# Layer stack with retention, neighbourhood attention and gated feed-forward blocks

A Trainium2 kernel in Tile, and a series of changes to it. Each change is traced through the code, then its result is given.

The kernel keeps the latent activations in eight `x` tiles and the context in `xcx`, and runs mixing and feed-forward layers over them, with most matmul operands split into a high and a low float32r part and multiplied by `mm3`. `Weights` streams slabs by DMA into `wr`, splits them into `wh` and `wl` slots, and counts the live ones against `nparts`. Normalisations are Python generators such as `ln_chain` and `rms_chain`, whose steps are written between the matmul jobs of the neighbouring layer through `adv` and `finish`. `first_jobs` starts a layer on the first 256 columns while the chain for the other half is still being written. Tile derives the waits between engines from the written order of reads and writes, and slots of each tag pass on when the last reader of the earlier tile is done.

## The inputs

The reference program's inputs, by name, type and shape:

~~~text
x: float32 [1, 512, 1024]
ffn1_pre_g: float32 [1, 1024]
ffn1_w_gu: float32 [1, 1024, 5632]
ffn1_w_down: float32 [1, 2816, 1024]
ffn1_post_g: float32 [1, 1024]
mix_pre_g: float32 [1, 1024]
w_in: float32 [1, 1024, 1792]
conv_w: float32 [1, 4, 512]
conv_b: float32 [1, 512]
w_rg: float32 [1, 8, 64, 64]
b_rg: float32 [1, 512]
w_ig: float32 [1, 8, 64, 64]
b_ig: float32 [1, 512]
lru_lambda: float32 [1, 512]
sinks: float32 [1, 8]
g_lru_out: float32 [1, 512]
g_attn_out: float32 [1, 512]
w_o: float32 [1, 1024, 1024]
mix_post_g: float32 [1, 1024]
ffn2_pre_g: float32 [1, 1024]
ffn2_w_gu: float32 [1, 1024, 5632]
ffn2_w_down: float32 [1, 2816, 1024]
ffn2_post_g: float32 [1, 1024]
c_2: float32 [1, 1024]
ctx_2: float32 [1, 256, 1024]
c_ctx_2: float32 [1024]
ada_w_2: float32 [2, 1024, 6144]
ada_b_2: float32 [2, 6144]
ln_g_2: float32 [2, 2, 1024]
ln_b_2: float32 [2, 2, 1024]
ffn_w13_2: float32 [2, 1024, 5632]
ffn_w2_2: float32 [2, 2816, 1024]
ret_w_in_2: float32 [1024, 6144]
ret_decay_2: float32 [2, 4]
ret_w_out_2: float32 [2048, 1024]
na_w_qkv_2: float32 [1024, 3072]
na_rpb_2: float32 [16, 15, 31]
na_w_out_2: float32 [1024, 1024]
mla_w_down_2: float32 [1024, 800]
mla_q_norm_2: float32 [512]
mla_kv_norm_2: float32 [256]
mla_w_uq_2: float32 [512, 1536]
mla_w_ukv_2: float32 [256, 2048]
mla_w_out_2: float32 [1024, 1024]
hg_w_in_2: float32 [1024, 5120]
hg_lower_bounds_2: float32 [2, 1024]
hg_norm_g_2: float32 [128]
hg_w_out_2: float32 [1024, 1024]
~~~

## The kernel

This version passes the check below. Parts that the changes do not touch are left out, as marked.

~~~python
import numpy as np
from contextlib import ExitStack
import concourse.bass as bass
import concourse.tile as tile
from concourse import mybir
from concourse.masks import make_identity
F = mybir.dt.float32
R = mybir.dt.float32r
AF = mybir.ActivationFunctionType
OP = mybir.AluOpType
AX = mybir.AxisListType
PSUM = bass.MemoryType.PSUM
P = 128
KT = 8
T = 512
TC = 256
NF = 22
RMS_EPS = 1e-6
LN_EPS = 1e-5
ALPHA = 4 ** 0.25
NEG = -1e30
CH_A = ((0, 9), (9, 18), (18, 22))
CH_B = ((0, 5), (5, 10), (10, 15), (15, 19), (19, 22))
LATE = 2
ALL = slice(0, T)
HALVES = (slice(0, 256), slice(256, 512))
BAND0 = (0, 8, 24, 32)
STOP = None
URGENT = 300
def f32(ap):
    return ap.bitcast(F)
def parts(nk):
    n = -(-nk // 4)
    per = -(-nk // n)
    return [(i, min(i + per, nk)) for i in range(0, nk, per)]
class Weights:
    def __init__(self, tc, pool, specs, nraw, nparts, ahead):
        self.nc, self.pool, self.specs = tc.nc, pool, specs
        self.nraw, self.nparts, self.ahead = nraw, nparts, ahead
        self.i = self.nd = self.ns = self.live = 0
        self.raw, self.parts = {}, {}
        self.hook = self.slot = None
    def load(self, upto):
        while self.nd < min(upto, len(self.specs)):
            ap = self.specs[self.nd][1]
            n = ap.shape[1]
            t = self.pool.tile([P, 512], F, tag="wr", name=f"wr{self.nd}", bufs=self.nraw)
            self.nc.sync.dma_start(out=t[:, :n], in_=ap)
            self.raw[self.nd] = t
            self.nd += 1
    def split(self, upto):
        while self.ns < min(upto, len(self.specs)):
            tag, ap, held = self.specs[self.ns]
            if not held and self.live == self.nparts:
                break
            n = ap.shape[1]
# ... lines 57 to 60 left out
            else:
                h = self.pool.tile([P, 512], R, tag="wh", name=f"wh{self.ns}", bufs=self.nparts)
                l = self.pool.tile([P, 512], R, tag="wl", name=f"wl{self.ns}", bufs=self.nparts)
# ... lines 64 to 69 left out
    def pump(self):
        self.split(self.i + self.ahead)
        self.load(self.ns + self.nraw)
    def many(self, tag, n):
        i = self.i
        assert all(self.specs[i + j][0] == tag for j in range(n)), (self.specs[i][0], tag)
        self.split(i + n)
        self.i += n
        self.pump()
        if self.hook is not None:
            self.hook()
        return [self.parts.pop(i + j) for j in range(n)]
    def done(self, n):
        self.live -= n
def body(tc, d, out, vcol):
# ... lines 85 to 87 left out
    def spool(name, **kw):
        g = tc.tile_pool(name=name, bufs=1, reuse_waits="tile", **kw)
        p = g.__enter__()
        open_pools.append(g)
        return p
    def close():
        open_pools.pop().__exit__(None, None, None)
    specs = []
    def slabs(tag, ap, held=False):
        for i in range(ap.shape[0]):
            specs.append((tag, ap[i], held))
    def ffn_specs(name, chunks):
        for c, (f0, f1) in enumerate(chunks):
            for f in range(f0, f1):
                slabs("gu", d[name + "_gu"][f], f == 2 and chunks is CH_A)
            for m in range(8):
                ap = d[f"{name}_dn{c}"][m]
                for k0, k1 in parts(f1 - f0):
                    specs.append(("dn", ap[:, k0 * P : k1 * P], c == len(chunks) - 1))
        for f in range(NF - LATE, NF):
            slabs("gu", d[name + "_gu"][f])
# ... lines 109 to 145 left out
    W = Weights(tc, base, specs, 4, 9, 4)
    def pmm():
        return psm.tile([P, 512], F, tag="mm", name="mm", bufs=4)
    def psmall():
        return psm.tile([P, 512], F, tag="sm", name="sm", bufs=2)
    def pax():
        return psm.tile([P, 512], F, tag="ax", name="ax", bufs=2)
    def t2(w=512):
        return base.tile([P, 512], F, tag="t2", name="t2", bufs=5)[:, :w]
    def tiny(n=8, tag="tiny", bufs=8):
        return base.tile([P, 16], F, tag=tag, name=tag, bufs=bufs)[:, :n]
    vec = base.tile([P, d["vec"].shape[1]], F, name="vec")
    ident = base.tile([P, P], F, name="ident")
    ones = base.tile([P, P], F, name="ones")
    mean_w = base.tile([P, P], F, name="mean_w")
    mhalf = base.tile([P, 4], F, name="mhalf")
    mlat = base.tile([P, 2, 48], F, name="mlat")
    mctx = base.tile([P, 2, 48], F, name="mctx")
    def v(name, k=0, n=1):
        return vec[:, vcol[name] + k : vcol[name] + k + n]
    x = [base.tile([P, T], F, name=f"x{k}") for k in range(KT)]
    aH = [base.tile([P, T], R, name=f"aH{k}") for k in range(KT)]
    aL = [base.tile([P, T], R, name=f"aL{k}") for k in range(KT)]
    acc = base.tile([P, T], F, name="acc")
    acc2 = base.tile([P, T], F, name="acc2")
    accc = base.tile([P, TC], F, name="accc")
    rpre = base.tile([P, T], F, name="rpre")
    def yc(k, shape=(P, T), dt=F):
        return base.tile(list(shape), dt, tag=f"yc{k}", name=f"yc{k}")
    def mm3(ps, wh, wl, xh, xl, start, stop):
        pe.matmul(ps, wh, xh, start=start, stop=False)
        pe.matmul(ps, wh, xl, start=False, stop=False)
        pe.matmul(ps, wl, xh, start=False, stop=stop)
    def job(ps, ws, xh, xl, cs, per=4, done=0):
        nk = len(xh)
        for k in range(nk):
            wh, wl = ws[k // per]
            ks = slice((k % per) * P, (k % per + 1) * P)
            mm3(ps, wh[:, ks], wl[:, ks], xh[k][:, cs], xl[k][:, cs], k == 0, k == nk - 1)
        W.done(done)
    def skewed(n, *stages):
        for s in range(n + len(stages) - 1):
            for i in range(len(stages) - 1, -1, -1):
                if 0 <= s - i < n:
                    stages[i](s - i)
            yield
    def split(h, l, src):
        act.copy(h, src)
        dve.tensor_tensor(out=l, in0=src, in1=f32(h), op=OP.subtract)
    def mul(o, a, b):
        dve.tensor_tensor(out=o, in0=a, in1=b, op=OP.mult)
    def add(o, a, b, e=None):
        (e or dve).tensor_tensor(out=o, in0=a, in1=b, op=OP.add)
    def sub(o, a, b):
        dve.tensor_tensor(out=o, in0=a, in1=b, op=OP.subtract)
    def stt(o, a, s, b, op0, op1, e=None):
        (e or dve).scalar_tensor_tensor(out=o, in0=a, scalar=s, in1=b, op0=op0, op1=op1)
    def stat(a, w, n, eps, factor, res):
        nt = w // P
        yield
        with tc.high_priority(URGENT):
            ps = psmall()
            for j in range(nt):
                for i, p in enumerate(a):
                    pe.matmul(ps[:, j : j + 1], p[:, j * P : (j + 1) * P], ones[:, 0:1], start=i == 0, stop=i == len(a) - 1)
            s = tiny(4)
            dve.tensor_scalar(out=s[:, :nt], in0=ps[:, :nt], scalar1=1.0 / n, scalar2=eps, op0=OP.mult, op1=OP.add)
            r = tiny(4)
            pool.tensor_tensor(out=r[:, :nt], in0=s[:, :nt], in1=mhalf[:, :nt], op=OP.pow)
            dg = base.tile([P, 512], F, tag="dg", name="dg", bufs=1)
            for j in range(nt):
                dve.tensor_scalar(out=dg[:, j * P : (j + 1) * P], in0=ident[:], scalar1=r[:, j : j + 1], scalar2=factor, op0=OP.mult, op1=OP.mult)
        yield
        with tc.high_priority(URGENT):
            pb = psmall()
            pe.matmul(pb[:, :w], ones[:], dg[:, :w], start=True, stop=True)
        res.append(pb[:, :w])
    def adv(ch, n=1):
        for _ in range(n):
            next(ch, None)
    def chained(*gs):
        for g in gs:
            yield from g
    def finish(ch):
        for _ in ch:
            pass
    def both(cs):
        return acc[:, cs], acc2[:, cs]
    def sq_acc(a, src, m):
        if m < 2:
            act.activation(out=a[m], in_=src, func=AF.Square)
        else:
            s = t2(src.shape[-1])
            act.activation(out=s, in_=src, func=AF.Square)
            add(a[m % 2], a[m % 2], s, dve if m % 2 else pool)
    def pre(cs, g):
        def high(m):
            act.activation(out=aH[m][:, cs], in_=x[m][:, cs], func=AF.Copy, scale=v(g, m))
        def low(m):
            stt(aL[m][:, cs], x[m][:, cs], v(g, m), f32(aH[m][:, cs]), OP.mult, OP.subtract)
            sq_acc(both(cs), x[m][:, cs], m)
        return high, low
    def rms_chain(cs, y, gpost, factor, after, tail):
        res = []
        w = cs.stop - cs.start
        yield from stat(both(cs), w, 1024, RMS_EPS, factor, res)
        def update(m):
            t = t2(w)
            stt(t, y[m][:, cs], v(gpost, m), res[0], OP.mult, OP.mult)
            add(x[m][:, cs], x[m][:, cs], t)
        yield from skewed(KT, update, *after)
        yield from tail(cs)
    def rpre_tail(cs):
        res = []
        yield from stat(both(cs), cs.stop - cs.start, 1024, RMS_EPS, 1.0, res)
        act.copy(rpre[:, cs], res[0])
    def no_tail(cs):
        return
        yield
    def ln_chain(z, a, oh, ol, w, scale, shift, xs, xb):
        yield
        with tc.high_priority(URGENT):
            pm = psmall()
            for i in range(2):
                pe.matmul(pm[:, :w], mean_w[:], a[i], start=i == 0, stop=i == 1)
        for m in range(KT):
            sub(z[m], z[m], pm[:, :w])
            sq_acc(a, z[m], m)
            if m % 2:
                yield
        res = []
        yield from stat(a, w, 1024, LN_EPS, 1.0, res)
        tt = {}
        def scaled(m):
            mul(z[m], z[m], res[0])
            if oh is not None:
                t = tt[m] = t2(w)
                act.activation(out=t, in_=z[m], func=AF.Identity, scale=scale(m), bias=shift(m))
                act.copy(oh[m], t)
            if xs is not None:
                pool.tensor_scalar(out=z[m], in0=z[m], scalar1=xs(m), scalar2=xb(m), op0=OP.mult, op1=OP.add)
        def low(m):
            if oh is not None:
                sub(ol[m], tt.pop(m), f32(oh[m]))
        yield from skewed(KT, scaled, low)
    def view(ts, cs):
        return [t[:, cs] for t in ts]
    def first_jobs(tag, n, chain, ctx_ops=None, ctx_n=0, ctx_chain=None, ctx_last=False):
        wss, pss, cts = [], [], []
        def ctx_jobs():
            if ctx_chain is not None:
                finish(ctx_chain)
            for j in range(n - ctx_n, n):
                if len(cts) % 2 == 0:
                    pc = pax()
                ct = pc[:, (len(cts) % 2) * 256 : (len(cts) % 2 + 1) * 256]
                cts.append(ct)
                job(ct, wss[j], ctx_ops[0], ctx_ops[1], slice(0, TC))
                if chain is not None:
                    adv(chain)
        for j in range(n):
            ps = pmm() if j < 4 else pax()
            ws = W.many(tag, 2)
            wss.append(ws)
            pss.append(ps)
            job(ps[:, HALVES[0]], ws, aH, aL, HALVES[0])
            if ctx_chain is not None and not ctx_last:
                adv(ctx_chain, 2)
            if chain is not None:
                adv(chain)
        if ctx_ops is not None and not ctx_last:
            ctx_jobs()
        if chain is not None:
            finish(chain)
        cs = HALVES[1]
        for k in range(KT):
            for ws, ps in zip(wss, pss):
                wh, wl = ws[k // 4]
                ks = slice((k % 4) * P, (k % 4 + 1) * P)
                mm3(ps[:, cs], wh[:, ks], wl[:, ks], aH[k][:, cs], aL[k][:, cs], k == 0, k == KT - 1)
        if ctx_last:
            ctx_jobs()
        W.done(2 * min(n, 4))
        return pss, cts
    def ffn(chain, chunks, use_r, evac, chain_of, n_first=6, ctx=None, ctx_chain=None, ctx_chain_of=None):
        n_last = chunks[-1][1] - chunks[-1][0]
        nh = max(max(b - a for a, b in chunks) + 1, 8 + n_last)
        nhc = max(b - a for a, b in chunks) + 1
        fs = spool("ffn")
        def h_slot(_=None):
            return tuple(fs.tile([P, T], R, tag=n, name=n, bufs=nh) for n in ("hH", "hL"))
        W.slot = h_slot
        def e2(w=512):
            return fs.tile([P, 512], F, tag="e2", name="e2", bufs=3)[:, :w]
        def act_h(g, u, cs, hh, hl):
            w = g.shape[-1]
            h, s = e2(w), e2(w)
            if use_r and cs is not None:
                t, s2 = t2(w), t2(w)
                mul(t, g, rpre[:, cs])
                act.activation(out=s, in_=t, func=AF.Silu)
                pool.tensor_tensor(out=s2, in0=s, in1=rpre[:, cs], op=OP.mult)
                mul(h, s2, u)
            else:
                act.activation(out=s, in_=g, func=AF.Silu)
                mul(h, s, u)
            split(hh, hl, h)
        n_last = chunks[-1][1] - chunks[-1][0]
        pend, pendc = first_jobs("gu", n_first, chain, ctx, n_first if ctx is not None else 0, ctx_chain)
        for c, (f0, f1) in enumerate(chunks):
            hs, hc = [], []
            for f in range(f0, f1):
                cs = HALVES[0] if f >= NF - LATE else ALL
                gu, guc = [], []
                if ctx is not None and not pendc:
                    pc = pax()
                for i in range(2):
# ... lines 363 to 367 left out
                    ps = pmm()
                    ws = W.many("gu", 2)
                    job(ps[:, cs], ws, aH, aL, cs, done=0 if ctx is not None else 2)
                    gu.append(ps)
                    if ctx is not None:
                        ct = pc[:, i * 256 : (i + 1) * 256]
                        job(ct, ws, ctx[0], ctx[1], slice(0, TC), done=2)
                        guc.append(ct)
                hh, hl = h_slot()
                act_h(gu[0][:, cs], gu[1][:, cs], cs, hh[:, cs], hl[:, cs])
                hs.append((hh, hl))
                if ctx is not None:
                    hh = fs.tile([P, TC], R, tag="hcH", name="hcH", bufs=nhc)
                    hl = fs.tile([P, TC], R, tag="hcL", name="hcL", bufs=nhc)
                    act_h(guc[0], guc[1], None, hh[:], hl[:])
                    hc.append((hh, hl))
            nk = f1 - f0
            ns, per = len(parts(nk)), parts(nk)[0][1]
            H, L = [a for a, _ in hs], [a for _, a in hs]
            Hc, Lc = [a for a, _ in hc], [a for _, a in hc]
            last = c == len(chunks) - 1
            wss = []
            chain1 = None
            for cs in HALVES if last else (ALL,):
                w = cs.stop - cs.start
                if chain1 is not None:
                    for f in range(NF - LATE, NF):
                        gu = []
                        for i in range(2):
                            ps = pmm()
                            job(ps[:, cs], W.many("gu", 2), aH, aL, cs, done=2)
                            gu.append(ps[:, cs])
                            adv(chain1, 3)
                        act_h(gu[0], gu[1], cs, *(t[:, cs] for t in hs[f - f0]))
                for m in range(8):
                    if len(wss) < 8:
                        wss.append(W.many("dn", ns))
                    else:
                        W.pump()
                    ps = pmm()
                    with_c = ctx is not None and cs.start == 0
                    job(ps[:, :w], wss[m], H, L, cs, per, done=ns if not (last or with_c) else 0)
                    with tc.high_priority(URGENT if last else 0):
                        evac(m, cs, ps[:, :w], c)
                    if with_c:
                        ct = pax()[:, :TC]
                        job(ct, wss[m], Hc, Lc, slice(0, TC), per, done=0 if last else ns)
                        with tc.high_priority(URGENT if last else 0):
                            evac(m, None, ct, c)
                    if chain1 is not None:
                        adv(chain1, 2)
                if last and chain1 is None:
                    chain1 = chain_of(cs)
                    if ctx is not None:
                        chain1 = chained(chain1, ctx_chain_of())
            if last:
                finish(chain1)
                close()
                return chain_of(HALVES[1])
    def post_evac(y, nc_last):
        def evac(m, cs, ps, c):
            if c == 0:
                act.copy(y[m][:, cs], ps)
            else:
                add(y[m][:, cs], y[m][:, cs], ps)
            if c == nc_last:
                sq_acc(both(cs), y[m][:, cs], m)
        return evac
    def vec_ops():
        n = [0]
        def new(w=8):
            n[0] += 1
            return base.tile([P, w], F, name=f"c{n[0]}")
        return new
    newv = vec_ops()
    def ada_work(todo):
        ap = spool("ada")
        cl = ap.tile([P, 1024], F, name="cl")
        cc = ap.tile([P, 1024], F, name="cc")
# ... lines 447 to 451 left out
        def load(n):
            if n < len(todo):
                l, i = todo[n]
                tiles[n] = ap.tile([P, 1024], F, tag="ad", name="ad", bufs=2)
                nc.sync.dma_start(out=tiles[n][:], in_=d["ada"][l, i])
        def gen():
            load(0)
            yield
            for n, (l, i) in enumerate(todo):
                load(n + 1)
                t = tiles.pop(n)
                for c, m in ((cl, mlat), (cc, mctx)):
                    if m is mctx and l == 1 and i >= 16:
                        continue
                    junk = ap.tile([P, 1024], F, tag="junk", name="junk", bufs=1)
                    dve.scalar_tensor_tensor(out=junk[:], in0=t[:], scalar=1.0, in1=c[:], op0=OP.mult, op1=OP.mult, accum_out=m[:, l, i : i + 1])
                    yield
        return gen()
    def hook_of(g, every):
        def hook():
            for _ in range(every):
                next(g, None)
        return hook
# ... lines 475 to 491 left out
    def start_chain():
        for cs in HALVES:
            yield from rpre_tail(cs)
# ... lines 495 to 502 left out
    def dump(ts):
        for k in range(KT):
            nc.sync.dma_start(out=out[k], in_=ts[k][:])
        while open_pools:
            close()
# ... lines 508 to 511 left out
    mask = mx.tile([P, 1, 256], F, name="mask")
    nc.scalar.dma_start(out=mask[:, 0, :], in_=d["mask"])
    sink = mx.tile([P, 8], F, name="sink")
# ... lines 515 to 531 left out
    s8 = mx.tile([P, 4], F, name="s8")
    stt(s8[:], la[4], -16.0, la[5], OP.mult, OP.add)
    s16 = mx.tile([P, 4], F, name="s16")
    dve.tensor_scalar(out=s16[:], in0=s8[:], scalar1=2.0, scalar2=None, op0=OP.mult)
    xc, rg, ig = [[t[:, c] for c in range(4)] for t in (mx.tile([P, 4, T], F, tag=n, name=n) for n in "XRI")]
    for c in range(4):
        xp = mx.tile([P, 516], F, tag="xp", name="xp", bufs=2)
# ... lines 539 to 544 left out
    kH = mx.tile([P, 640], R, name="kH")
    kL = mx.tile([P, 640], R, name="kL")
    pool.memset(f32(kH[:, 0:128]), 0.0)
    pool.memset(f32(kL[:, 0:128]), 0.0)
    vH = [mx.tile([P, 4, P], R, name=f"vH{i}") for i in range(2)]
    vL = [mx.tile([P, 4, P], R, name=f"vL{i}") for i in range(2)]
# ... lines 551 to 553 left out
    def win():
        ps = pmm()
        job(ps[:], W.many("win", 2), aH, aL, ALL, done=2)
        return ps
# ... lines 558 to 582 left out
    for c in range(4):
        h = mx.tile([P, T], R, tag="ptH", name="xcH", bufs=4)
        l = mx.tile([P, T], R, tag="ptL", name="xcL", bufs=4)
# ... lines 586 to 615 left out
    S = mx.tile([P, 4, T], F, tag="R", name="S").rearrange("p a (b c) -> p (a b) c", b=2)
    yat = mx.tile([P, 4, T], F, tag="I", name="yat")
    atsq = [mx.tile([P, T], F, name=f"atsq{i}") for i in range(2)]
    for n in range(4):
# ... lines 620 to 647 left out
        for kt in kts:
            for i in range(2):
# ... lines 650 to 652 left out
                h = mx.tile([P, T], R, tag="ptH", name="ptH", bufs=4)
                l = mx.tile([P, T], R, tag="ptL", name="ptL", bufs=4)
# ... lines 655 to 668 left out
    r_at = mx.tile([P, T], F, name="r_at")
# ... lines 670 to 673 left out
    big = [mx.tile([P, 4, T], R, tag=n, name="wo" + n) for n in "RX"]
    slots = [(t[:, 2 * i], t[:, 2 * i + 1]) for t in big for i in range(2)]
    slots += [tuple(mx.tile([P, T], R, tag=n, name=n, bufs=4) for n in ("ptH", "ptL")) for _ in range(4)]
# ... lines 677 to 717 left out
    def mod(tile_, l, i):
        return lambda m: tile_[:, l, 8 * i + m : 8 * i + m + 1]
# ... lines 720 to 724 left out
    def modulate_in(cs):
        tt = {}
        def high(m):
            a = tt[m] = t2(cs.stop - cs.start)
            dve.tensor_scalar(out=a, in0=x[m][:, cs], scalar1=mod(mlat, 0, 1)(m), scalar2=mod(mlat, 0, 0)(m), op0=OP.mult, op1=OP.add)
            act.copy(aH[m][:, cs], a)
            act.activation(out=x[m][:, cs], in_=x[m][:, cs], func=AF.Copy, scale=ALPHA)
        def low(m):
            sub(aL[m][:, cs], tt.pop(m), f32(aH[m][:, cs]))
        return high, low
# ... lines 735 to 744 left out
    xcx = [l0.tile([P, TC], F, name=f"xc{k}") for k in range(KT)]
# ... lines 746 to 754 left out
    def joined(mt, l, i, lm, scale_i, shift_i):
        g, b = v("ln_g", 16 * l + 8 * i, 8), v("ln_b", 16 * l + 8 * i, 8)
        s1, sh = mt[:, lm, 8 * scale_i : 8 * scale_i + 8], mt[:, lm, 8 * shift_i : 8 * shift_i + 8]
        a, c = newv(), newv()
        mul(a[:], g, s1)
        mul(c[:], b, s1)
        add(c[:], c[:], sh)
        return (lambda m: a[:, m : m + 1]), (lambda m: c[:, m : m + 1])
    def resid(l, i):
        a, c = newv(), newv()
        dve.tensor_scalar(out=a[:], in0=v("ln_g", 16 * l + 8 * i, 8), scalar1=ALPHA, scalar2=None, op0=OP.mult)
        dve.tensor_scalar(out=c[:], in0=v("ln_b", 16 * l + 8 * i, 8), scalar1=ALPHA, scalar2=None, op0=OP.mult)
        return (lambda m: a[:, m : m + 1]), (lambda m: c[:, m : m + 1])
# ... lines 768 to 772 left out
    cH, cL = [], []
    def ctx_in():
        for k in range(KT):
            t = yc(k, (P, 2, TC), R)
            cH.append(t[:, 0])
            cL.append(t[:, 1])
        for k in range(KT):
            a = t2(TC)
            dve.tensor_scalar(out=a, in0=xcx[k][:], scalar1=mod(mctx, 0, 1)(k), scalar2=mod(mctx, 0, 0)(k), op0=OP.mult, op1=OP.add)
            split(cH[k], cL[k], a)
            pool.tensor_scalar(out=xcx[k][:], in0=xcx[k][:], scalar1=ALPHA, scalar2=None, op0=OP.mult)
        yield
    CS = slice(0, TC)
    def sum_acc(a, z, m):
        e, o = (dve if m % 2 else pool), a[m % 2]
        if m >= 2:
            add(o, z(m - 2) if m < 4 else o, z(m), e)
    def both_c():
        return accc[:], rpre[:, CS]
    def res_evac(gl, gc, n_last):
        def evac(m, cs, ps, c):
            zs = (lambda i: xcx[i][:]) if cs is None else (lambda i: x[i][:, cs])
            z = zs(m)
            g = (gc if cs is None else gl)(m)
            stt(z, ps, g, z, OP.mult, OP.add)
            if c == n_last:
                sum_acc(both_c() if cs is None else both(cs), zs, m)
        return evac
    def ln_lat(cs, j, r):
        return ln_chain(view(x, cs), both(cs), view(aH, cs), view(aL, cs), cs.stop - cs.start, *j, *r)
    def ln_ctx(j, r):
        return ln_chain([t[:] for t in xcx], both_c(), cH, cL, TC, *j, *r)
    pss, cts = first_jobs("rqk", 4, ch, (cH, cL), 4, ctx_in(), True)
    rp = spool("ret")
    lg = rp.tile([P, 8], F, name="lg")
    nlg = rp.tile([P, 8], F, name="nlg")
    cb = rp.tile([P, 8], F, name="cb")
    nc.scalar.dma_start(out=nlg[:], in_=d["decay"].broadcast_to([P, 8]))
    act.activation(out=nlg[:], in_=nlg[:], func=AF.Exp)
    dve.tensor_scalar(out=lg[:], in0=nlg[:], scalar1=-1.0, scalar2=None, op0=OP.mult)
    evac_mix = res_evac(mod(mlat, 0, 2), mod(mctx, 0, 2), 1)
    def ret_out(h, yH, yL, ycH, ycL):
        for m in range(8):
            ws = W.many("ro", 1)
            ps = pmm()
            job(ps[:], ws, yH, yL, ALL)
            evac_mix(m, ALL, ps[:], 0)
            ct = pax()[:, :TC]
            job(ct, ws, ycH, ycL, CS, done=1)
            evac_mix(m, None, ct, 0)
    prev = None
    for h in range(4):
        if h:
            pss, cts = [], []
            for m in range(4):
                ws = W.many("rqk", 2)
                ps = pmm()
                job(ps[:], ws, aH, aL, ALL)
                pss.append(ps)
                if m % 2 == 0:
                    pc = pax()
                ct = pc[:, (m % 2) * TC : (m % 2 + 1) * TC]
                job(ct, ws, cH, cL, CS, done=2)
                cts.append(ct)
        rope = rp.tile([P, 2, T], F, tag="C", name="rope")
        nc.sync.dma_start(out=rope[:], in_=d["rope"])
        qk = []
        for n in range(2):
            p1, p2 = pss[2 * n : 2 * n + 2]
            if n == 0:
                oh = [rp.tile([P, T], R, tag=f"q{i}H", name="qH") for i in range(2)]
                ol = [rp.tile([P, T], R, tag=f"q{i}L", name="qL") for i in range(2)]
                oc = [rp.tile([P, 2, TC], R, tag=f"qc{i}", name="qc") for i in range(2)]
                hl = [(oh[i][:], ol[i][:]) for i in range(2)]
                hc = [(oc[i][:, 0], oc[i][:, 1]) for i in range(2)]
            else:
                oh = [rp.tile([P, T + TC], R, tag=f"k{i}H", name="kH") for i in range(2)]
                ol = [rp.tile([P, T + TC], R, tag=f"k{i}L", name="kL") for i in range(2)]
# ... lines 851 to 877 left out
        G = rp.tile([P, 896], F, tag="G", name="G")
        g2 = rp.tile([P, 2, T], F, tag="C", name="g2").rearrange("p a b -> p (a b)")[:, :896]
# ... lines 880 to 885 left out
        C = rp.tile([P, 2, T], F, tag="C", name="C")
# ... lines 887 to 897 left out
        for s, ps in enumerate(pvs):
            hh = rp.tile([P, 512], R, tag=f"v{s}H", name="vH")
            ll = rp.tile([P, 512], R, tag=f"v{s}L", name="vL")
# ... lines 901 to 903 left out
        def scores(s, qs, w):
            ps = pax()
            for i in range(2):
                mm3(ps[:, :w], kh[i][:, s * P : (s + 1) * P], kl[i][:, s * P : (s + 1) * P], *qs[i], i == 0, i == 1)
            return ps[:, :w]
        def weigh(ps, D):
            w = ps.shape[-1]
            t = t2(w)
            stt(t, ps, 1.0 / 16, D, OP.mult, OP.mult)
            hh = rp.tile([P, T], R, tag="attH", name="attH", bufs=2)[:, :w]
            ll = rp.tile([P, T], R, tag="attL", name="attL", bufs=2)[:, :w]
            split(hh, ll, t)
            return hh, ll
        pys = [pmm() for _ in range(4)]
        ps = scores(0, ql, T)
        for s in range(6):
            D = G[:, 384 - 128 * s : 896 - 128 * s] if s < 4 else C[:, s - 4]
# ... lines 921 to 928 left out
        yr = [rp.tile([P, T], F, tag=f"q{j // 2}{'HL'[j % 2]}", name="yr") for j in range(4)]
# ... lines 930 to 937 left out
        yrc = [rp.tile([P, 2, TC], F, tag=f"qc{i}", name="yrc") for i in range(2)]
# ... lines 939 to 945 left out
        rl = rp.tile([P, 2, T], F, tag="C", name="rl")
        yH, yL, ycH, ycL = [], [], [], []
        for j in range(4):
# ... lines 949 to 960 left out
            hh = rp.tile([P, T], R, tag=f"v{j}H", name="yH")
            ll = rp.tile([P, T], R, tag=f"v{j}L", name="yL")
# ... lines 963 to 969 left out
            if j % 2 == 0:
                tt = [rp.tile([P, 2, TC], R, tag=f"v{4 + j // 2}{'HL'[i]}", name="ycx") for i in range(2)]
# ... lines 972 to 980 left out
        if h == 2:
            def slot(n):
                i = n - first_o
                if i < 2:
                    return tuple(rp.tile([P, T + TC], R, tag=f"k{i}{c}", name="wo") for c in "HL")
                if i < 4:
                    return tuple(rp.tile([P, T], R, tag=f"att{c}", name="wo", bufs=2) for c in "HL")
                if i < 6:
                    return tuple(rp.tile([P, T], R, tag=f"q{i - 4}{c}", name="wo") for c in "HL")
                if i == 6:
                    t = rp.tile([P, 2, T], R, tag="C", name="wo")
                    return t[:, 0], t[:, 1]
                return tuple(rp.tile([P, 2, TC], R, tag=f"qc{i}", name="wo").rearrange("p a b -> p (a b)") for i in range(2))
            first_o = [n for n, x_ in enumerate(specs) if x_[0] == "ro"][-8]
            W.slot = slot
    yH, yL, ycH, ycL = prev
    chain1 = None
    wss = []
    for cs in HALVES:
        for m in range(8):
            if len(wss) < 8:
                wss += W.many("ro", 1)
            else:
                W.pump()
            ps = pmm()
            job(ps[:, :256], wss[m : m + 1], yH, yL, cs)
            with tc.high_priority(URGENT):
                evac_mix(m, cs, ps[:, :256], 1)
            if chain1 is None:
                ct = pax()[:, :TC]
                job(ct, wss[m : m + 1], ycH, ycL, CS)
                with tc.high_priority(URGENT):
                    evac_mix(m, None, ct, 1)
            else:
                adv(chain1, 4)
        if chain1 is None:
            chain1 = chained(ln_lat(cs, j_l00, r_00), ln_ctx(j_c00, r_00))
        else:
            finish(chain1)
    close()
    ch = ln_lat(HALVES[1], j_l00, r_00)
    if STOP == "mixl0":
        finish(ch)
        return dump(x)
    evac_f0 = res_evac(mod(mlat, 0, 5), mod(mctx, 0, 5), len(CH_B) - 1)
    ch = ffn(ch, CH_B, False, evac_f0, lambda cs: ln_lat(cs, j_l01, r_01), 4, (cH, cL), None, lambda: ln_ctx(j_c01, (None, None)))
    if STOP == "l0":
        finish(ch)
        return dump(x)
    pss, cts = first_jobs("nqk", 4, ch, (cH, cL), 4)
    close()
    na = spool("na")
    dr = spool("dr", space=bass.MemoryType.DRAM)
    nmask = na.tile([P, 4, 32], F, name="nmask")
    nc.scalar.dma_start(out=nmask[:], in_=d["nmask"])
    evac_na = res_evac(mod(mlat, 1, 2), None, 1)
    qs, ks, kcs, vbs, vcs, os_ = {}, {}, {}, {}, {}, {}
    def q_evac(p, ps):
        t = t2()
        act.activation(out=t.rearrange("p (c r q) -> p c r q", c=4, r=8), in_=ps.rearrange("p (r c q) -> p c r q", r=8, c=4), func=AF.Copy, scale=0.125)
        hh = na.tile([P, T], R, tag="qH", name="qH", bufs=2)
        ll = na.tile([P, T], R, tag="qL", name="qL", bufs=2)
        split(hh[:], ll[:], t)
        qs[p] = hh, ll
    def k_evac(p, ps, ct):
        hh = na.tile([P, T], R, tag="kH", name="kH", bufs=2)
        ll = na.tile([P, T], R, tag="kL", name="kL", bufs=2)
        split(hh[:], ll[:], ps)
        ks[p] = hh, ll
        t = na.tile([P, 2, TC], R, tag="kc", name="kc", bufs=2)
        split(t[:, 0], t[:, 1], ct)
        kcs[p] = t
    def qk_jobs(p):
        for m in range(2):
            ws = W.many("nqk", 2)
            ps = pmm()
            job(ps[:], ws, aH, aL, ALL)
            if m == 0:
                W.done(2)
                q_evac(p, ps[:])
                yield
            else:
                ct = pax()[:, :TC]
# ... lines 1064 to 1066 left out
    def v_jobs(g):
        ws = W.many("nv", 4)
        scr = dr.tile([T, 256], F, tag="scr", name="scr", bufs=2)
        vc = [na.tile([P, 2, 2, 192], R, tag="vc", name="vc", bufs=3) for _ in range(2)]
        for s in range(6):
            if s % 2 == 0:
                pb = pmm()
            ps = pb[:, (s % 2) * 256 : (s % 2 + 1) * 256]
            for k in range(KT):
                wh, wl = ws[k // 2]
                kk = slice((k % 2) * 256, (k % 2 + 1) * 256)
                if s < 4:
                    xh, xl_ = aH[k][:, s * P : (s + 1) * P], aL[k][:, s * P : (s + 1) * P]
                else:
                    xh, xl_ = cH[k][:, (s - 4) * P : (s - 3) * P], cL[k][:, (s - 4) * P : (s - 3) * P]
                mm3(ps, xh, xl_, wh[:, kk], wl[:, kk], k == 0, k == KT - 1)
            if s < 4:
                vr = na.tile([P, 256], F, tag="vr", name="vr", bufs=1)
                act.copy(vr[:], ps)
                nc.sync.dma_start(out=scr[s * P : (s + 1) * P], in_=vr[:])
            else:
                for i in range(2):
                    pool.memset(f32(vc[i][:, :, s - 4, 64:128]), 0.0)
                    src = ps[:, i * P : (i + 1) * P].rearrange("p (h f) -> p h f", h=2)
                    o = [vc[i][:, e, s - 4].rearrange("p (h f) -> p h f", h=3)[:, 0:3:2] for e in range(2)]
                    split(o[0], o[1], src)
            if s == 3:
                sv = scr.rearrange("(k r c) f -> k r c f", k=2, r=4, c=64)
                for i in range(2):
                    vb = na.tile([P, 8, P], F, tag="vb", name="vb", bufs=3)
                    for c in range(4):
                        for kt in range(2):
                            nc.sync.dma_start(out=vb[:, 2 * c + kt], in_=sv[kt, :, BAND0[c] : BAND0[c] + 32, i * P : (i + 1) * P])
                    vbs[2 * g + i] = vb
            yield
        W.done(4)
        for i in range(2):
            vcs[2 * g + i] = vc[i]
    def out_jobs(g):
        oh, ol = [os_[2 * g + i][0] for i in range(2)], [os_[2 * g + i][1] for i in range(2)]
        for m in range(8):
            if m % 2 == 0:
                w, = W.many("no", 1)
            o = (m % 2) * 256
            ps = pmm()
            job(ps[:], [(w[0][:, o : o + 256], w[1][:, o : o + 256])], oh, ol, ALL, done=m % 2)
            evac_na(m, ALL, ps[:], 0)
            yield
    def attend(p):
# ... lines 1116 to 1119 left out
        for i in range(2):
            hd = 2 * p + i
            hs = slice(64 * i, 64 * i + 64)
            U = na.tile([P, 272], F, tag="U", name="U", bufs=1)
# ... lines 1124 to 1126 left out
            for c in range(4):
                ub = na.tile([P, 8, 32], F, tag="ub", name="ub", bufs=2)
# ... lines 1129 to 1136 left out
                Pt = na.tile([P, 512], F, tag="Pt", name="Pt", bufs=5)
# ... lines 1138 to 1154 left out
            def transposed(n):
                pt = pax()
                for c in range(4):
                    pe.transpose(pt[:, c * P : (c + 1) * P], Ps[c][:, n * P : (n + 1) * P], ident[:])
                return pt
            def ctx_part(kt, first, last):
                pt = transposed(2 + kt)
                hh = na.tile([P, T], R, tag="pH", name="pH", bufs=2)
                ll = na.tile([P, T], R, tag="pL", name="pL", bufs=2)
                split(hh[:], ll[:], pt[:])
                yield
                mm3(po[:], vw[kt][0], vw[kt][1], hh[:], ll[:], first, last)
            yield from ctx_part(0, i == 0, False)
            for kt in range(2):
                pt = transposed(kt)
                pl = na.tile([P, T], F, tag="pl", name="pl", bufs=2)
                act.copy(pl[:], pt[:])
                yield
                for c in range(4):
                    cs = slice(c * P, (c + 1) * P)
                    pe.matmul(po[hs, cs], vb[:, 2 * c + kt, hs], pl[:, cs], start=False, stop=False)
            yield from ctx_part(1, False, i == 1)
        t = t2()
        act.copy(t.rearrange("p (r c q) -> p r c q", r=8, c=4), po.rearrange("p (c r q) -> p r c q", c=4, r=8))
        hh = na.tile([P, T], R, tag="oH", name="oH", bufs=2)
        ll = na.tile([P, T], R, tag="oL", name="oL", bufs=2)
        split(hh[:], ll[:], t)
        os_[p] = hh, ll
        yield
    for p in range(2):
        q_evac(p, pss[2 * p][:])
        k_evac(p, pss[2 * p + 1][:], cts[2 * p + 1])
    for p in range(8):
        gs = []
        if 1 <= p < 7:
            gs.append(qk_jobs(p + 1))
        if p % 2 and p < 7:
            gs.append(v_jobs((p + 1) // 2))
        if p % 2 == 0 and p > 0:
            gs.append(out_jobs(p // 2 - 1))
        bg = chained(*gs)
        at = attend(p)
        adv(at)
        if p == 0:
            finish(v_jobs(0))
        for _ in at:
            adv(bg)
        finish(bg)
    oh, ol = [os_[6 + i][0] for i in range(2)], [os_[6 + i][1] for i in range(2)]
    chain1 = None
    wss = []
    for cs in HALVES:
        for m in range(8):
            if m % 2 == 0 and len(wss) < 4:
                wss += W.many("no", 1)
            else:
                W.pump()
            w = wss[m // 2]
            o = (m % 2) * 256
            ps = pmm()
            job(ps[:, :256], [(w[0][:, o : o + 256], w[1][:, o : o + 256])], oh, ol, cs, done=m % 2 if cs.stop == T else 0)
            with tc.high_priority(URGENT):
                evac_na(m, cs, ps[:, :256], 1)
            if chain1 is not None and m >= 1:
                adv(chain1, 1 if m < 4 else 3)
        if chain1 is None:
            chain1 = ln_lat(cs, j_l10, r_10)
        else:
            finish(chain1)
    close()
    close()
    ch = ln_lat(HALVES[1], j_l10, r_10)
    if STOP == "mixl1":
        finish(ch)
        return dump(x)
    evac_f1 = res_evac(mod(mlat, 1, 5), None, len(CH_A) - 1)
    g11 = lambda m: v("ln_g", 24, 8)[:, m : m + 1]
    b11 = lambda m: v("ln_b", 24, 8)[:, m : m + 1]
    def last_chain(cs):
        yield from ln_chain(view(x, cs), both(cs), None, None, cs.stop - cs.start, None, None, g11, b11)
        for k in range(KT):
            nc.sync.dma_start(out=out[k][:, cs], in_=x[k][:, cs])
    ch = ffn(ch, CH_A, False, evac_f1, last_chain)
    finish(ch)
    while open_pools:
        close()
def tiles_T(a):
    return np.ascontiguousarray(a.T.reshape(-1, P, a.shape[0]))
def slab8(w):
    n = w.shape[1] // P
    return np.ascontiguousarray(w.reshape(2, 4, P, n, P).transpose(3, 0, 2, 1, 4).reshape(n, 2, P, 512))
def slab_rows(w):
    nk, n = w.shape[0] // P, w.shape[1] // P
    return np.ascontiguousarray(w.reshape(nk, P, n, P).transpose(2, 1, 0, 3).reshape(n, P, nk * P))
def gu_tiles(w):
    return np.ascontiguousarray(slab8(w).reshape(2, NF, 2, P, 512).transpose(1, 0, 2, 3, 4).reshape(NF, 4, P, 512))
def block_pairs(w):
    o = np.zeros((P, 4, P), np.float32)
    for c in range(4):
        o[:64, c, :64] = w[2 * c]
        o[64:, c, 64:] = w[2 * c + 1]
    return o.reshape(P, 512)
def kernel(**inputs):
    import concourse.bacc as bacc
    from concourse.bass_utils import run_bass_kernel_spmd
    I = {k: np.asarray(a) for k, a in inputs.items()}
    A = {"xT": tiles_T(I["x"][0]), "ctxT": tiles_T(I["ctx_2"][0])}
# ... lines 1262 to 1273 left out
    A["vec"] = np.ascontiguousarray(np.concatenate(vecs, 1))
    def put_ffn(name, gu, dn, chunks):
        A[name + "_gu"] = gu_tiles(gu)
        for c, (f0, f1) in enumerate(chunks):
            A[f"{name}_dn{c}"] = slab_rows(dn[f0 * P : f1 * P])
# ... lines 1279 to 1321 left out
    A["nmask"] = nm
    nc = bacc.Bacc("TRN2", target_bir_lowering=False, num_devices=1)
    d = {k: nc.dram_tensor(f"in_{k}", a.shape, F, kind="ExternalInput").ap() for k, a in A.items()}
    out = nc.dram_tensor("out_0", (KT, P, T), F, kind="ExternalOutput").ap()
    with tile.TileContext(nc) as tc:
        if True:
            body(tc, d, out, vcol)
    r = run_bass_kernel_spmd(nc, [{f"in_{k}": a for k, a in A.items()}], core_ids=[0])
# ... lines 1330 to 1332 left out
~~~

## The check

Each version is built for the chip and then run in the instruction-level simulator with its race detector on. The run must end, and the outputs must be finite and agree with the reference within bounds. A version can fail by a data race (a PSUM bank conflict among them), a semaphore race, a deadlock, NaN or inf, wrong values, a read of memory that it has not written, or a refusal by the build. The simulator fills memory that was never written with NaN and refuses most reads of bytes that still belong to an earlier tile. Tile gives a tile its slot at its first write; tiles of one tag take their slots in the order in which the code first writes them, while other ready work may be reordered; a deadlock over slots is found when the kernel is built.

## Change 1, to the kernel above

~~~diff
--- before.py
+++ after.py
@@ -1009,12 +1009,11 @@
             if chain1 is None:
                 ct = pax()[:, :TC]
                 job(ct, wss[m : m + 1], ycH, ycL, CS)
-                with tc.high_priority(URGENT):
-                    evac_mix(m, None, ct, 1)
+                evac_mix(m, None, ct, 1)
             else:
-                adv(chain1, 4)
+                adv(chain1, 1 if m < 4 else 3)
         if chain1 is None:
-            chain1 = chained(ln_lat(cs, j_l00, r_00), ln_ctx(j_c00, r_00))
+            chain1 = ln_lat(cs, j_l00, r_00)
         else:
             finish(chain1)
     close()
~~~

The change drops `ln_ctx(j_c00, r_00)` from `chain1` at the end of the retention mix, evacuates the context tile at ordinary priority, and advances `chain1` by smaller steps. Two things are to be checked: whether `cH`, `cL` and `xcx` hold the normalised context when `ffn` uses them, and whether `ln_lat` for the first half has written `aH` and `aL` before `first_jobs` reads them.

`ctx_in` fills `cH` and `cL` with the split of the modulated context and scales `xcx` by `ALPHA`. The retention jobs read that pair, and `evac_mix(m, None, ct, 1)` completes the retention sum in `xcx`. The removed `ln_ctx(j_c00, r_00)` is the call that takes this sum, normalises `xcx` and rewrites `cH` and `cL`. What now stands between the mix loop and `ch = ffn(` is `close()`, an `ln_lat` over `x`, `aH` and `aL`, and the making of `evac_f0`. `ffn` therefore receives the context from before the retention in `(cH, cL)`, and an unnormalised residual in `xcx`.

The latent side holds. In the second pass `chain1` gets 4 × 1 + 4 × 3 = 16 steps and then `finish(chain1)`, so `low(7)` has written `aL[7]` before `ffn` starts.

`evac_f0` adds the wrong context FFN onto the wrong residual. `ln_ctx(j_c01, (None, None))` turns that sum into the `cH` and `cL` which the `nqk` and `nv` jobs read. Every byte involved has been written, so the outputs are finite but computed from the wrong context.

Verdict: it gives wrong values.

Result: the version gave wrong values.

~~~text
output 0 (1, 512, 1024): relative error 2.280e-01 (under 2e-2 is asked for); farthest at (0, 174, 570): -4.276442527770996 for 4.530412673950195
~~~

## Change 2, to the kernel above

~~~diff
--- before.py
+++ after.py
@@ -223,9 +223,6 @@
     def adv(ch, n=1):
         for _ in range(n):
             next(ch, None)
-    def chained(*gs):
-        for g in gs:
-            yield from g
     def finish(ch):
         for _ in ch:
             pass
@@ -327,7 +324,7 @@
             ctx_jobs()
         W.done(2 * min(n, 4))
         return pss, cts
-    def ffn(chain, chunks, use_r, evac, chain_of, n_first=6, ctx=None, ctx_chain=None, ctx_chain_of=None):
+    def ffn(chain, chunks, use_r, evac, chain_of, n_first=6, ctx=None, ctx_chain=None):
         n_last = chunks[-1][1] - chunks[-1][0]
         nh = max(max(b - a for a, b in chunks) + 1, 8 + n_last)
         nhc = max(b - a for a, b in chunks) + 1
@@ -397,7 +394,7 @@
                             ps = pmm()
                             job(ps[:, cs], W.many("gu", 2), aH, aL, cs, done=2)
                             gu.append(ps[:, cs])
-                            adv(chain1, 3)
+                            adv(chain1, 2)
                         act_h(gu[0], gu[1], cs, *(t[:, cs] for t in hs[f - f0]))
                 for m in range(8):
                     if len(wss) < 8:
@@ -407,19 +404,15 @@
                     ps = pmm()
                     with_c = ctx is not None and cs.start == 0
                     job(ps[:, :w], wss[m], H, L, cs, per, done=ns if not (last or with_c) else 0)
-                    with tc.high_priority(URGENT if last else 0):
-                        evac(m, cs, ps[:, :w], c)
+                    evac(m, cs, ps[:, :w], c)
                     if with_c:
                         ct = pax()[:, :TC]
                         job(ct, wss[m], Hc, Lc, slice(0, TC), per, done=0 if last else ns)
-                        with tc.high_priority(URGENT if last else 0):
-                            evac(m, None, ct, c)
+                        evac(m, None, ct, c)
                     if chain1 is not None:
-                        adv(chain1, 2)
+                        adv(chain1)
                 if last and chain1 is None:
                     chain1 = chain_of(cs)
-                    if ctx is not None:
-                        chain1 = chained(chain1, ctx_chain_of())
             if last:
                 finish(chain1)
                 close()
@@ -1004,30 +997,32 @@
                 W.pump()
             ps = pmm()
             job(ps[:, :256], wss[m : m + 1], yH, yL, cs)
-            with tc.high_priority(URGENT):
-                evac_mix(m, cs, ps[:, :256], 1)
+            evac_mix(m, cs, ps[:, :256], 1)
             if chain1 is None:
                 ct = pax()[:, :TC]
                 job(ct, wss[m : m + 1], ycH, ycL, CS)
-                with tc.high_priority(URGENT):
-                    evac_mix(m, None, ct, 1)
+                evac_mix(m, None, ct, 1)
             else:
-                adv(chain1, 4)
+                adv(chain1, 1 if m < 4 else 3)
         if chain1 is None:
-            chain1 = chained(ln_lat(cs, j_l00, r_00), ln_ctx(j_c00, r_00))
+            chain1 = ln_lat(cs, j_l00, r_00)
         else:
             finish(chain1)
     close()
     ch = ln_lat(HALVES[1], j_l00, r_00)
+    chc = ln_ctx(j_c00, r_00)
     if STOP == "mixl0":
         finish(ch)
+        finish(chc)
         return dump(x)
     evac_f0 = res_evac(mod(mlat, 0, 5), mod(mctx, 0, 5), len(CH_B) - 1)
-    ch = ffn(ch, CH_B, False, evac_f0, lambda cs: ln_lat(cs, j_l01, r_01), 4, (cH, cL), None, lambda: ln_ctx(j_c01, (None, None)))
+    ch = ffn(ch, CH_B, False, evac_f0, lambda cs: ln_lat(cs, j_l01, r_01), 4, (cH, cL), chc)
+    chc = ln_ctx(j_c01, (None, None))
     if STOP == "l0":
         finish(ch)
+        finish(chc)
         return dump(x)
-    pss, cts = first_jobs("nqk", 4, ch, (cH, cL), 4)
+    pss, cts = first_jobs("nqk", 4, ch, (cH, cL), 4, chc)
     close()
     na = spool("na")
     dr = spool("dr", space=bass.MemoryType.DRAM)
@@ -1184,6 +1179,9 @@
     for p in range(2):
         q_evac(p, pss[2 * p][:])
         k_evac(p, pss[2 * p + 1][:], cts[2 * p + 1])
+    def chain_all(gs):
+        for g in gs:
+            yield from g
     for p in range(8):
         gs = []
         if 1 <= p < 7:
@@ -1192,7 +1190,7 @@
             gs.append(v_jobs((p + 1) // 2))
         if p % 2 == 0 and p > 0:
             gs.append(out_jobs(p // 2 - 1))
-        bg = chained(*gs)
+        bg = chain_all(gs)
         at = attend(p)
         adv(at)
         if p == 0:
@@ -1213,8 +1211,7 @@
             o = (m % 2) * 256
             ps = pmm()
             job(ps[:, :256], [(w[0][:, o : o + 256], w[1][:, o : o + 256])], oh, ol, cs, done=m % 2 if cs.stop == T else 0)
-            with tc.high_priority(URGENT):
-                evac_na(m, cs, ps[:, :256], 1)
+            evac_na(m, cs, ps[:, :256], 1)
             if chain1 is not None and m >= 1:
                 adv(chain1, 1 if m < 4 else 3)
         if chain1 is None:
~~~

The change passes both `ln_ctx` chains to the following `first_jobs` as `ctx_chain`, evacuates at ordinary priority, advances `chain1` by smaller steps, and replaces `chained` with `chain_all`. Two things are to be checked: whether two `sm` slots and one `dg` slot can serve `chain` and `ctx_chain` interleaved, and whether `ctx_jobs` reads `cH` and `cL` only after the matching `ln_ctx` has written them.

Counted in `next` calls, `ln_chain` writes `pm` in step 2 and last reads it in step 5, writes `ps` and `dg` in step 7, and writes `pb` in step 8, read until step 15. For each of four j, `first_jobs` gives `ctx_chain` two steps and `chain` one. The `sm` order is context `pm` (j = 0), latent `pm` (j = 1), then context `ps` and `pb` (j = 3). Context `pm` ends at j = 2, and `s` reads `ps` before `pb` is written, so two tiles are live at most. Latent `ps` and its `dg` come at the third `adv(chain)` inside `ctx_jobs`, after latent `pm` ended at the first and after context `pb` has read the earlier `dg`. Each slot waits only for reads already written.

`ctx_jobs` opens with `finish(ctx_chain)`, which writes through `low(7)`, the last write to `cL`; `job(ct, wss[j], ctx_ops[0], ctx_ops[1], slice(0, TC))` follows. Tile orders those matmuls behind the writes. Both calls receive the matching `chc`, and `chain_all` yields from the same list in the same order.

Verdict: it passes the check.

Result: the version passed the check.

## Change 3, to the kernel above

~~~diff
--- before.py
+++ after.py
@@ -264,10 +264,9 @@
         yield
     def ln_chain(z, a, oh, ol, w, scale, shift, xs, xb):
         yield
-        with tc.high_priority(URGENT):
-            pm = psmall()
-            for i in range(2):
-                pe.matmul(pm[:, :w], mean_w[:], a[i], start=i == 0, stop=i == 1)
+        pm = psmall()
+        for i in range(2):
+            pe.matmul(pm[:, :w], mean_w[:], a[i], start=i == 0, stop=i == 1)
         for m in range(KT):
             sub(z[m], z[m], pm[:, :w])
             sq_acc(a, z[m], m)
~~~

The change issues the mean matmuls of `ln_chain` at ordinary priority, while `stat` keeps `URGENT`. Two things are to be checked: whether the two `sm` slots can always pass between `pm` and the `ps` and `pb` tiles of `stat` under the mixed priorities, and whether both matmuls into `pm` read `a[0]` and `a[1]` before `sq_acc` overwrites them.

The chains are written one after another: `chained` runs `ln_lat` to its end before `ln_ctx`, and each `chain1` meets `finish(chain1)` before the next `ln_lat` is advanced. Within a chain, `ps` sums the squares that `sq_acc` made from `z[m]`, and each `z[m]` comes from `sub(z[m], z[m], pm[:, :w])`. All eight reads of `pm` are therefore over before `ps` can be complete, and none of them needs `ps`, whatever its priority. `pb` needs `dg`, which needs `r`, `s` and so the one read of `ps`. A chain thus can go on with one `sm` slot at a time, and the second slot covers a `pb` still being read while the next chain's `pm` starts. Tiles of the tag are first written in code order, so the raised `ps` cannot overtake an earlier `pm`.

The first overwrite of `a[0]` is the `Square` of `z[0]`, and that of `a[1]` the `Square` of `z[1]`. Both inputs come from a `sub` that reads the finished `pm`, so it follows the matmuls for i = 0 and i = 1. Both old sums have been read by then, at any priority.

Verdict: it passes the check.

Result: the version passed the check.

## Change 4, on top of change 2

~~~diff
--- before.py
+++ after.py
@@ -203,22 +203,20 @@
     def stat(a, w, n, eps, factor, res):
         nt = w // P
         yield
-        with tc.high_priority(URGENT):
-            ps = psmall()
-            for j in range(nt):
-                for i, p in enumerate(a):
-                    pe.matmul(ps[:, j : j + 1], p[:, j * P : (j + 1) * P], ones[:, 0:1], start=i == 0, stop=i == len(a) - 1)
-            s = tiny(4)
-            dve.tensor_scalar(out=s[:, :nt], in0=ps[:, :nt], scalar1=1.0 / n, scalar2=eps, op0=OP.mult, op1=OP.add)
-            r = tiny(4)
-            pool.tensor_tensor(out=r[:, :nt], in0=s[:, :nt], in1=mhalf[:, :nt], op=OP.pow)
-            dg = base.tile([P, 512], F, tag="dg", name="dg", bufs=1)
-            for j in range(nt):
-                dve.tensor_scalar(out=dg[:, j * P : (j + 1) * P], in0=ident[:], scalar1=r[:, j : j + 1], scalar2=factor, op0=OP.mult, op1=OP.mult)
+        ps = psmall()
+        for j in range(nt):
+            for i, p in enumerate(a):
+                pe.matmul(ps[:, j : j + 1], p[:, j * P : (j + 1) * P], ones[:, 0:1], start=i == 0, stop=i == len(a) - 1)
+        s = tiny(4)
+        dve.tensor_scalar(out=s[:, :nt], in0=ps[:, :nt], scalar1=1.0 / n, scalar2=eps, op0=OP.mult, op1=OP.add)
+        r = tiny(4)
+        pool.tensor_tensor(out=r[:, :nt], in0=s[:, :nt], in1=mhalf[:, :nt], op=OP.pow)
+        dg = base.tile([P, 512], F, tag="dg", name="dg", bufs=1)
+        for j in range(nt):
+            dve.tensor_scalar(out=dg[:, j * P : (j + 1) * P], in0=ident[:], scalar1=r[:, j : j + 1], scalar2=factor, op0=OP.mult, op1=OP.mult)
         yield
-        with tc.high_priority(URGENT):
-            pb = psmall()
-            pe.matmul(pb[:, :w], ones[:], dg[:, :w], start=True, stop=True)
+        pb = psmall()
+        pe.matmul(pb[:, :w], ones[:], dg[:, :w], start=True, stop=True)
         res.append(pb[:, :w])
     def adv(ch, n=1):
         for _ in range(n):
@@ -261,10 +259,9 @@
         yield
     def ln_chain(z, a, oh, ol, w, scale, shift, xs, xb):
         yield
-        with tc.high_priority(URGENT):
-            pm = psmall()
-            for i in range(2):
-                pe.matmul(pm[:, :w], mean_w[:], a[i], start=i == 0, stop=i == 1)
+        pm = psmall()
+        for i in range(2):
+            pe.matmul(pm[:, :w], mean_w[:], a[i], start=i == 0, stop=i == 1)
         for m in range(KT):
             sub(z[m], z[m], pm[:, :w])
             sq_acc(a, z[m], m)
~~~

The change issues the statistics and broadcast of `stat` and the mean matmuls of `ln_chain` at ordinary priority. Two things are to be checked: whether the two `sm` slots are always released for the next `pm`, `ps` or `pb` when two chains interleave in `first_jobs`, and whether the single `dg` slot is read by its `pb` matmul before another `stat` call rewrites it.

In `first_jobs` with n = 4 and `ctx_last` false, `ctx_chain` takes steps 1 to 8 over the four j and `chain` takes steps 1 to 4. A chain writes `pm` in step 2, finishes reading it in step 5, writes `ps` in step 7 and `pb` in step 8. At j = 3 the latent `pm` holds one `sm` slot; the other, freed by the context `pm` at j = 2, serves context `ps` and, after `s` has read it, context `pb`. `finish(ctx_chain)` ends `pb`, and the latent chain's step 5 ends its `pm` before step 7 asks for `ps`. The written order never needs a third slot. First writes of the tag keep that order, so the earliest unissued instruction always finds its slot at ordinary priority.

Context `dg` is written in step 7 and read by `pe.matmul(pb[:, :w], ones[:], dg[:, :w], start=True, stop=True)` in step 8, both inside one `adv(ctx_chain, 2)`. The latent `dg` is written at the third `adv(chain)` of `ctx_jobs`. With `bufs=1` its first write waits for that matmul, which needs nothing from step 7 or later of the latent chain.

Verdict: it passes the check.

Result: the version passed the check.
